# A change to a kernel

A Trainium2 kernel in raw Bass. Each change is traced through the code before it is run; then its result is given, and at the end why.

## The inputs

From the reference program:

~~~python
D_MODEL = 1024
BATCH = 1
SEQ = 1024
DEPTH = 2
N_A = DEPTH // 2
N_B = DEPTH - N_A
EPS = 1e-6
NH_A = 4
DV_A = D_MODEL // NH_A
DQK_A = DV_A // 2
CHUNK = 64
GATE_CAP = 15.0
QK_W = NH_A * DQK_A
V_W = NH_A * DV_A
IN_A = 2 * QK_W + 2 * V_W + 2 * NH_A
NH_B = 16
KVH_B = 2
GRP_B = NH_B // KVH_B
DH_B = 64
WINDOW = 128
BLK = WINDOW
D_FF = ((8 * D_MODEL // 3 + 255) // 256) * 256
kernel_name = "yoco_mlstm_swa_sink_hybrid"
_drawn_inputs = setup_inputs
def setup_inputs(seed: int = 0) -> dict:
    key = jax.random.key(seed)
    ks = jax.random.split(key, 24)
    f32 = jnp.float32
    nrm = lambda k, shape, scale: jax.random.normal(k, shape, f32) * scale
    b_i = nrm(ks[4], (N_A, NH_A), 0.1)
    b_f = 3.0 + nrm(ks[5], (N_A, NH_A), 0.5)
    return {
        "x": nrm(ks[0], (BATCH, SEQ, D_MODEL), 1.0),
        "a_norm": 1.0 + nrm(ks[1], (N_A, D_MODEL), 0.02),
        "a_w_in": nrm(ks[2], (N_A, D_MODEL, IN_A), D_MODEL ** -0.5),
        "a_b_gates": jnp.concatenate([b_i, b_f], axis=-1),
        "a_head_norm": 1.0 + nrm(ks[3], (N_A, V_W), 0.02),
        "a_w_out": nrm(ks[6], (N_A, V_W, D_MODEL), V_W ** -0.5),
        "kv_norm": 1.0 + nrm(ks[7], (D_MODEL,), 0.02),
        "w_kv": nrm(ks[8], (D_MODEL, 2 * KVH_B * DH_B), D_MODEL ** -0.5),
        "b_kv": nrm(ks[9], (2 * KVH_B * DH_B,), 0.02),
        "b_norm": 1.0 + nrm(ks[10], (N_B, D_MODEL), 0.02),
        "b_w_q": nrm(ks[11], (N_B, D_MODEL, NH_B * DH_B), D_MODEL ** -0.5),
        "b_b_q": nrm(ks[12], (N_B, NH_B * DH_B), 0.02),
        "b_sinks": nrm(ks[13], (N_B, NH_B), 0.5),
        "b_w_out": nrm(ks[14], (N_B, NH_B * DH_B, D_MODEL), (NH_B * DH_B) ** -0.5),
        "b_b_out": nrm(ks[15], (N_B, D_MODEL), 0.02),
        "ffn_norm": 1.0 + nrm(ks[16], (DEPTH, D_MODEL), 0.02),
        "w_gate_up": nrm(ks[17], (DEPTH, D_MODEL, 2 * D_FF), D_MODEL ** -0.5),
        "w_down": nrm(ks[18], (DEPTH, D_FF, D_MODEL), D_FF ** -0.5),
        "final_norm": 1.0 + nrm(ks[19], (D_MODEL,), 0.02),
    }
def setup_inputs(seed=0):
    import zlib
    import numpy as np
    out = dict(_drawn_inputs(seed))
    spreads = {}
    factors = {'a_head_norm': 5.13,
     'kv_norm': 8.0,
     'b_kv': 25.358,
     'b_norm': 8.0,
     'b_b_q': 8.0,
     'b_sinks': 64.0,
     'b_b_out': 26.237,
     'ffn_norm': 3.032,
     'final_norm': 8.04}
    for name, (base, spread) in spreads.items():
        noise = np.random.default_rng([zlib.crc32(name.encode()), seed]).standard_normal(out[name].shape)
        drawn = base * np.exp(spread * noise) if base else spread * noise
        out[name] = __import__('jax').numpy.asarray(drawn.astype(out[name].dtype))
    for name, factor in factors.items():
        out[name] = (out[name] * factor).astype(out[name].dtype)
    return out
~~~

## The kernel

This version passes the check below. Parts that the changes do not touch are left out, as marked.

~~~python
from contextlib import ExitStack
import concourse.bass as bass
from concourse import mybir
F32 = mybir.dt.float32
F32R = mybir.dt.float32r
U32 = mybir.dt.uint32
ALU = mybir.AluOpType
ACT = mybir.ActivationFunctionType
AX_X = mybir.AxisListType.X
P = 128
EPS = 1e-6
GATE_CAP = 15.0
NH_A = 4
NH_B = 16
DH_B = 64
RAW = 3
RING = 6
# ... lines 18 to 23 stand in the diff
BANK_4567 = {4: 1, 5: 1, 6: 1, 7: 1}
BANK_45 = {4: 1, 5: 1}
BANK_67 = {6: 1, 7: 1}
NORM = {0: 4, 1: 4, 2: 4, 3: 4}
# ... lines 28 to 30 left out
    for stage in stages:
# ... lines 32 to 34 left out
class BankUses:
    def __init__(self):
        self.before = [0] * 8
# ... lines 38 to 43 left out
    def stage(self, uses):
        base = {b: self.so_far(b) for b in uses}
        for b, n in uses.items():
            self.before[b] += n
        return base
# ... lines 49 to 55 left out
NQ = 7
# ... lines 57 to 64 left out
        self.index, self.layer, self.part, self.number, self.slot = index, layer, part, number, slot
# ... lines 66 to 75 left out
        self.rows = ()
class Unit:
    def __init__(self, base, turn=0):
        if isinstance(turn, int):
# ... lines 80 to 86 stand in the diff
        return Unit(self.base + k, self.turn)
def yoco_kernel(nc, x, a_norm, a_w_in, a_b_gates, a_head_norm, a_w_out, kv_norm, w_kv, b_kv,
                b_norm, b_w_q, b_b_q, b_sinks, b_w_out, b_b_out, ffn_norm, w_gate_up, w_down,
                final_norm, out):
    _, S, D = x.shape
    KT = D // P
    TT = S // P
# ... lines 94 to 96 left out
    DV = D // NH_A
    DQK = DV // 2
    assert S == 1024 and D == 1024 and DQK == P and FT % 2 == 0 and TT == 8 and KT == 8
    QK_SCALE = float(DQK) ** -0.5
# ... lines 101 to 112 stand in the diff
    items, rows, runs, run_rows = [], [], [[], []], [[], []]
    preps, load_at = [[], []], {}
    for l in range(2):
        def add_item(kind, width):
            it = Item(len(items), kind, l, width)
            items.append(it)
            runs[l].append(it)
            return it
        def add_row(part, number, slot):
            r = Resident(len(rows), l, part, number, slot)
# ... lines 123 to 192 left out
    def refill_needs(it, q):
        before = items[it.n - 1]
# ... lines 195 to 224 left out
    with ExitStack() as ctx:
        base = (nc.sbuf_base + 31) // 32 * 32
        KB = 1024
        TILE = 4 * KB
        o_xh, o_xl = base, base + 8 * TILE
        o_raw = o_xl + 8 * TILE
        o_ring = o_raw + RAW * TILE
        o_X = o_ring + 2 * RING * TILE
        o_R = o_X + 8 * TILE
        o_T = o_R + 8 * TILE
        o_C = o_T + 4 * TILE + 64
        def at(name, shape, off, dt=F32):
            return nc.alloc_sbuf_tensor_at(name, shape, dt, offset=off)
# ... lines 238 to 242 left out
        X = at("X", [P, TT, D], o_X)
        yT = at("yT", [P, KT, S], o_R)
# ... lines 245 to 297 left out
        qe = at("q_e_inter", [P, S], o_T + 2 * TILE)
        cols = at("gate_cols", [P, TT, 3, NH_A], o_T + 3 * TILE)
        decay = at("decay", [P, NH_A * TT], o_T + 3 * TILE + 512)
        hsq = at("h_sumsq", [P, 3, TT], o_T + 3 * TILE + 1024)
        dn = at("den", [P, TT, 3], o_T + 3 * TILE + 1280)
        hjunk = at("h_squares", [P, DV], o_T + 3 * TILE + 2048)
        G = at("gate_stack", [P, S], o_T)
        negm = at("neg_M", [NH_A, S], o_T + TILE)
        einter = at("e_inter", [NH_A, S], o_T + 2 * TILE)
        chunk_mask = at("chunk_mask", [NH_A, S], o)
# ... lines 308 to 317 stand in the diff
        key_lo = at("key_w_lo", [P, 1024], o_R + 7 * TILE, F32R)
        off = [o_C]
        def const(name, shape, dt=F32):
            n = 4
            for s in shape[1:]:
                n *= s
            t = at(name, shape, off[0], dt)
            off[0] += (n + 31) // 32 * 32
            assert off[0] <= nc.sbuf_usable_end
            return t
        ident = const("ident", [P, P])
        mask_neg = const("mask_neg", [P, P])
        keep_le = const("keep_le", [P, P])
        keepT_cur = const("keepT_cur", [P, P])
        keepT_prev = const("keepT_prev", [P, P])
        neghalf = const("neghalf", [P, TT])
        ssq = const("ssq", [P, TT])
        ms = const("ms", [P, TT])
        rstd = const("rstd", [P, TT])
        hn = const("head_norm", [P, KT])
        bgate = const("b_gates", [P, 2])
        mprev = const("m_prev", [NH_A, 3, TT])
        gcol = const("gain_cols", [P, 5, KT])
        bkv = const("b_kv", [P, 2])
# ... lines 342 to 348 stand in the diff
        raw_loaded = [sem(f"raw_loaded{r}") for r in range(RAW)]
        gate_w_cleared, gate_w_loaded = sem("gate_w_cleared"), sem("gate_w_loaded")
        unit_gained = sem("unit_gained")
        hi_ready, lo_ready = sem("hi_ready"), sem("lo_ready")
        unit_begun = sem("unit_begun")
        bank_full = [sem(f"bank_full{b}") for b in range(8)]
        bank_free = [sem(f"bank_free{b}") for b in range(8)]
# ... lines 356 to 363 left out
        ssum, hi_s, loA, loS = sem("stream_sums"), sem("stream_hi"), sem("stream_lo_plain"), sem("stream_lo_sums")
# ... lines 365 to 392 left out
        bout_loaded, bout_added = sem("bout_loaded"), sem("bout_added")
        scores_ready, probsT_ready, oT_ready = sem("scores_ready"), sem("probsT_ready"), sem("oT_ready")
        blank_set, sink_set, prev_copied, merged, negmax_ready = (
            sem("blank_set"), sem("sink_set"), sem("prev_copied"), sem("merged"), sem("negmax_ready"))
        probs_ready, rcp_ready, probs_scaled, pt_ready, oT_copied = (
            sem("probs_ready"), sem("rcp_ready"), sem("probs_scaled"), sem("pt_ready"), sem("oT_copied"))
# ... lines 399 to 411 left out
        def load_form(eng, r, q):
            if q == 0 and r.prep is None:
                done = 2 * r.number + (r.part == "down") + 1
                for b in range(3):
                    eng.wait_ge(head_stored[b], 16 * (3, 2, 2)[b] * done)
            if q == 0 and r.prep is not None:
                for b in range(2):
                    eng.wait_ge(prep_stored[b], staged(NQ * r.prep + NQ - 1, b))
            eng.dma_start(forms[:, r.slot, q].bitcast(F32), scr_w[r.layer, r.index % (4 + FP), q]).then_inc(row_in[q], 16)
# ... lines 421 to 470 left out
        def _(sp):
# ... lines 472 to 481 left out
            def load_head(h, turn, units=range(6)):
                first = [h * DQK, NH_A * DQK + h * DQK, 2 * NH_A * DQK + h * DV, 2 * NH_A * DQK + h * DV + P,
# ... lines 484 to 592 left out
            def store_prep(j, q):
                r, k = prep_rows[j], NQ * j + q
                sp.wait_ge(prep_lo, k + 1)
                sp.dma_start(scr_w[r.layer, r.index % (4 + FP), q], prep_out[k % 2][:].bitcast(F32)).then_inc(prep_stored[k % 2], 16)
# ... lines 597 to 610 left out
            def run(l):
# ... lines 612 to 614 left out
                for it in its:
# ... lines 616 to 619 left out
                    if i + 2 < len(its):
                        nxt = its[i + 2]
                        if i < 6 or i >= 8:
                            stream_used(it)
# ... lines 624 to 630 stand in the diff
                                    sp.wait_ge(y_stored[j], 32 * NH_A)
                            else:
                                sp.wait_ge(oT_stored, 32 * PAIRS)
                        if nxt.kind == "down":
# ... lines 635 to 695 left out
            sp.wait_ge(lo_ready, U_KV)
            sp.wait_ge(unit_begun, U_KV - 1)
# ... lines 698 to 706 left out
            for q in range(3, NQ):
                load_form(sp, out_rows[1], q)
# ... lines 709 to 711 left out
            for u in range(PAIRS):
                un = Unit(U_Q + u)
                raw_is_free(un)
                if u == 0:
                    sp.wait_ge(prod, NQ * last_of_run[0].n + un.raw + 1)
                dst = raw[:, un.raw, :].rearrange("p (k a d) -> p k a d", k=KT, a=2)
# ... lines 718 to 724 stand in the diff
            sp.wait_ge(oT_stored, 32 * 6)
            for i in range(2):
# ... lines 727 to 736 stand in the diff
        @block.gpsimd
        def _(pool):
            pool.memset(raw[:, 0, :], 0.0).then_inc(gate_w_cleared, 1)
            pool.memset(neghalf[:], -0.5).then_inc(const_step, 1)
            pool.memset(ident[:], 0.0).then_inc(const_step, 1)
            pool.memset(mask_neg[:], 0.0).then_inc(const_step, 1)
            for t in (keep_le, keepT_cur, keepT_prev):
# ... lines 744 to 761 left out
            def gain(u):
# ... lines 763 to 769 left out
                pool.tensor_tensor(v, v, g, ALU.mult).then_inc(unit_gained, 1)
# ... lines 771 to 791 left out
            def stream_sums(it, between=None):
# ... lines 793 to 796 left out
                if local(it) == 0:
                    pool.wait_ge(unit_begun, (U_KV, UNITS)[it.layer] - 1)
# ... lines 799 to 810 left out
            def stream_lo(it, q):
                m = mats[it.width]
                pool.wait_ge(hi_s, NQ * it.n + q + 1)
                pool.tensor_tensor(blocks(m[:, q, 1, :], it.width), stream_source(it, q),
                                   blocks(m[:, q, 0, :].bitcast(F32), it.width), ALU.subtract
                                   ).then_inc(loS, 4 if it.plain else 1)
# ... lines 817 to 895 left out
            pool.wait_ge(lo_ready, u3.n)
            pool.tensor_tensor(wl[:, u3.slot, :], raw[:, u3.raw, :], wh[:, u3.slot, :].bitcast(F32), ALU.subtract
                               ).then_inc(lo_ready, 1)
# ... lines 899 to 946 left out
            for q in SUM_A:
                stream_lo(items[0], q)
# ... lines 949 to 952 left out
            for j in range(1, 2 + PAIRS):
                gain(Unit(U_KV + j))
            pool.wait_ge(scores_ready, 1)
            pool.dma_start(bout[:], b_b_out[0, :].partition_broadcast(P)).then_inc(bout_loaded, 16)
# ... lines 957 to 963 stand in the diff
                stream_lo(runs[1][0], q)
            stream_sums(runs[1][1])
            run(1)
        @block.scalar
        def _(act):
            uses = BankUses()
            def write_hi(u):
# ... lines 971 to 977 stand in the diff
                if norm * TT + t:
                    act.wait_ge(ssq_ready, norm * TT + t)
                act.activation(junk[:], X[:, t, :], ACT.Square, accum_out=ssq[:, t:t + 1]).then_inc(ssq_ready, 1)
            def xt_hi(K, t):
                for j in range(2):
                    b = 2 * (t % 2) + j
                    act.wait_ge(bank_full[b], K[b] + t // 2 + 1)
                    act.activation(xh[:, 4 * j:4 * j + 4, t * P:(t + 1) * P],
                                   ps[:, b, :].rearrange("p (k n) -> p k n", k=4), ACT.Copy
# ... lines 987 to 1006 left out
            def stream_hi(it, q):
                if q in PLAIN_A or it.plain:
                    act.wait_ge(stream_loaded[stream_buffer(it)], stream_arrived[it.n])
                else:
                    act.wait_ge(ssum, 4 * it.n + (0, 1, 3, 3, 4)[SUM_A[q] + 1])
                if local(it):
                    act.wait_ge(prod, refill_needs(it, q))
                w = it.width
                act.activation(blocks(mats[w][:, q, 0, :], w), stream_source(it, q), ACT.Copy
                               ).then_inc(hi_s, 4 if it.plain and q == 3 else 1)
            def square_of(norm, i, t, e):
                act.wait_ge(ssq_ready, norm * TT + 2 * i + e)
                act.activation((junk_p if norm == 2 else junk_s)[:], X[:, t, :], ACT.Square,
                               accum_out=ssq[:, t:t + 1]).then_inc(ssq_ready, 1)
# ... lines 1021 to 1026 left out
            def x_form_hi(l, step, g):
# ... lines 1028 to 1033 left out
                if step == 6:
                    act.wait_ge(prod, NQ * runs[l][8].n + 4)
# ... lines 1036 to 1039 left out
                if g < 2 and step < 4:
                    act.wait_ge(prod, NQ * runs[l][7].n + q + 1)
                act.activation(quarter(g, q, 0), x_form_source(g, step), ACT.Copy).then_inc(done, 1)
# ... lines 1043 to 1048 left out
            def up_out(it, q):
# ... lines 1050 to 1056 left out
                if q == 0:
# ... lines 1058 to 1060 left out
                    act.activation(p11[:], ps[:, a, :], ACT.Copy).then_inc(u_act, 1)
                if q == 1:
# ... lines 1063 to 1065 left out
                    act.activation(p15[:], ps[:, c, :], ACT.Copy).then_inc(u_act, 1)
# ... lines 1067 to 1167 left out
            for half in range(2):
# ... lines 1169 to 1171 left out
                act.activation(ig[:, c], ps[0:NH_A, b, :], ACT.Tanh, scale=1.0 / GATE_CAP,
                               bias=bgate[0:NH_A, 1:2])
                act.activation(fg[:, c], ps[32:32 + NH_A, b, :], ACT.Tanh, scale=1.0 / GATE_CAP,
                               bias=bgate[32:32 + NH_A, 1:2]).then_inc(bank_free[b], 1)
# ... lines 1176 to 1190 left out
            def head(h, turn, first, last=False):
                un = [Unit(U_HEADS + j, turn) for j in range(6)]
# ... lines 1193 to 1196 left out
                for half in range(2):
                    act.wait_ge(bank_full[half], K[half] + 1)
# ... lines 1199 to 1206 left out
                for half in range(2):
                    act.wait_ge(bank_full[2 + half], K[2 + half] + 1)
# ... lines 1209 to 1213 left out
                def v_tiles(t0):
                    K = uses.stage(BANK_4567)
                    for t in range(t0, t0 + 4):
                        b = 4 + t % 4
                        act.wait_ge(bank_full[b], K[b] + 1)
                        act.activation(v1[:, t, 0:DV], ps[:, b, 0:DV], ACT.Copy).then_inc(bank_free[b], 1)
# ... lines 1220 to 1239 left out
                act.activation(flat, flat, ACT.Exp).then_inc(E_ready, 1)
# ... lines 1241 to 1245 left out
                def gate_sigmoid(j, half):
                    b_o = 2 * j + half
                    act.wait_ge(bank_full[b_o], Ko[j][b_o] + 1)
# ... lines 1249 to 1284 left out
            run(0)
            act.wait_ge(prod, NQ * (last_of_run[0].n + 1))
            for j in range(1, LEAD + 2):
# ... lines 1288 to 1336 stand in the diff
            uses = BankUses()
            def write_lo(u):
                if u.base >= UNITS:
                    return
                dve.wait_ge(hi_ready, u.n + 1)
                dve.tensor_tensor(unit_lo(u), unit_raw(u), unit_hi(u).bitcast(F32), ALU.subtract
                                  ).then_inc(lo_ready, 1)
            def mean_square(norm, t):
                dve.wait_ge(ssq_ready, norm * TT + t + 1)
                dve.tensor_scalar(ms[:, t:t + 1], ssq[:, t:t + 1], 1.0 / D, EPS, ALU.mult, ALU.add
# ... lines 1347 to 1376 left out
            def stream_lo(it, q):
                m = mats[it.width]
                if it.plain and q == 1:
                    dve.wait_ge(loS, 4 * it.n)
                dve.wait_ge(hi_s, NQ * it.n + (7 if it.plain and q == 3 else q + 1))
                dve.tensor_tensor(blocks(m[:, q, 1, :], it.width), stream_source(it, q),
                                  blocks(m[:, q, 0, :].bitcast(F32), it.width), ALU.subtract
                                  ).then_inc(loS if it.plain and q == 1 or not it.plain and q in SUM_A else loA,
                                             4 if it.plain and q == 1 else 1)
            def add_product(it, q):
# ... lines 1387 to 1390 left out
                if it.kind == "out" and it.rows[0].number == 0:
                    if l == 0:
                        dve.wait_ge(x_loaded[t], 32)
                    else:
                        dve.wait_ge(bout_added, TT)
# ... lines 1396 to 1401 left out
                before = x4_early[:, c] if it.n == 0 and q in (1, 6) else xv
                dve.tensor_tensor(xv, ps[:, s + BANK_OF[q], :], before, ALU.add).then_inc(d_add, 1)
# ... lines 1404 to 1619 left out
            def head(h, turn, first, last=False):
                un = [Unit(U_HEADS + j, turn) for j in range(6)]
# ... lines 1622 to 1624 left out
                Kq = uses.stage(BANK_01)
# ... lines 1626 to 1668 left out
                for j in range(2):
                    dve.wait_ge(bank_full[2 + j], K[2 + j] + 1)
# ... lines 1671 to 1674 left out
                for j in range(2):
                    dve.wait_ge(bank_full[j], Ks[j] + 1)
# ... lines 1677 to 1687 left out
                for c in range(TT):
# ... lines 1689 to 1694 left out
                    dve.wait_ge(bank_full[b], Ks[b] + i // 4 + 1)
# ... lines 1696 to 1701 left out
                    dve.reciprocal(dn[:, c, 2:3], dn[:, c, 1:2]).then_inc(den_ready, 1)
                    if c < TT - 1:
                        i = 2 * c + 1
                        b = 4 + i % 4
                        dve.wait_ge(bank_full[b], Ks[b] + i // 4 + 1)
# ... lines 1707 to 1709 left out
                        else:
                            dve.scalar_tensor_tensor(new, C[:, c % 2, 0:W1], decay[:, ds(h * TT + c, 1)],
                                                     ps[:, b, 0:W1], ALU.mult, ALU.add).then_inc(bank_free[b], 1)
# ... lines 1713 to 1717 left out
            dve.tensor_scalar(bq[:, 1, :], bq[:, 0, :], ATT_SCALE, None, ALU.mult).then_inc(bq_scaled, 1)
# ... lines 1719 to 1729 left out
            for half in range(2):
                dve.wait_ge(bank_full[half], K[half] + 1)
                dve.tensor_scalar(kTb[:, half * 512:half * 512 + 3 * P], ps[:, half, 0:3 * P], bkv[:, 0:1], None, ALU.add
                                  ).then_inc(bank_free[half], 1)
            dve.wait_ge(bank_full[2], K[2] + 1)
# ... lines 1735 to 1740 left out
            for half in range(2):
                b = 4 + half
                dve.wait_ge(bank_full[b], K[b] + 1)
                dve.tensor_scalar(vT[:, half * 512:(half + 1) * 512], ps[:, b, :], bkv[:, 1:2], None, ALU.add
                                  ).then_inc(bank_free[b], 1)
            uses.stage(BANK_67)
            K = uses.stage(BANK_45)
            for j in range(2):
# ... lines 1749 to 1795 stand in the diff
            uses = BankUses()
            mm = nc.tensor.matmul
            after_pair = [False]
            def begin(first_matmul):
                first_matmul.then_inc(unit_begun, 2 if after_pair[0] else 1)
                after_pair[0] = False
            def three_passes(b, halves, ah, al, bh, bl, start, stop):
                c = [slice(half * 512, (half + 1) * 512) for half in range(2)]
                ms_ = [mm(ps[:, b + half, :], ah, t[:, c[half]], start=start and t is bh, stop=False)
                       for half in halves for t in (bh, bl)]
                ms_ += [mm(ps[:, b + half, :], al, bh[:, c[half]], start=False, stop=stop) for half in halves]
                if stop:
                    for half, m in zip(halves, ms_[-len(halves):]):
                        m.then_inc(bank_full[b + half], 1)
                return ms_[0]
            def columns(u, b0, K, between=None):
                pe.wait_ge(lo_ready, u.n + 1)
                for half in range(2):
                    pe.wait_ge(bank_free[b0 + half], K[b0 + half])
# ... lines 1815 to 1818 left out
            def column_step(u, b0, halves, k):
                w = slice(k * P, (k + 1) * P)
                m0 = three_passes(b0, halves, unit_hi(u)[:, w], unit_lo(u)[:, w],
                                  xh[:, k, :], xl[:, k, :], k == 0, k == KT - 1)
                if k == 0 and halves[0] == 0:
                    begin(m0)
            def x_transposes(norm, K, t):
                pe.wait_ge(xs_ready, norm * TT + t + 1)
                for j in range(2):
# ... lines 1828 to 1833 left out
                    m.then_inc(bank_full[b], 1)
            def end_of_norm(norm, Kn, u):
                K = uses.stage(BANK_45)
                for half in range(2):
                    if half == 0:
                        pe.wait_ge(lo_ready, u.n + 1)
# ... lines 1840 to 1848 left out
            def operands(it, q):
# ... lines 1850 to 1854 left out
                if it.opens_chunk:
                    pe.wait_ge(row_in[q], 16 * (it.rows[-1].index + 1))
# ... lines 1857 to 1859 left out
            def bank_is_read(it, q):
                before = items[it.n - 2] if local(it) >= 2 else None
                if OPENS[q] and before is not None:
                    if before.up:
                        pe.wait_ge(u_dve, 5 * up_no[before.n] + {0: 4, 1: 5 if before.plain else 3, 3: 1}[q])
                    else:
                        pe.wait_ge(d_add, NQ * down_no[before.n] + {0: 7, 1: 6, 3: 4}[q])
# ... lines 1867 to 1890 left out
            def plain_item(it):
# ... lines 1892 to 1895 left out
                def block_product(j, groups):
                    slot, block, bank = parts[j]
# ... lines 1898 to 1973 left out
            def head(h, turn, first):
                un = [Unit(U_HEADS + j, turn) for j in range(6)]
# ... lines 1976 to 2011 left out
                for c in range(TT):
                    t = slice(c * P, (c + 1) * P)
                    m = mm(ps[:, c // 4, (c % 4) * P:(c % 4 + 1) * P], kT[:, t], qT[:, t], start=True, stop=True)
                    if c % 4 == 3:
                        m.then_inc(bank_full[c // 4], 1)
                K = uses.stage(BANK_23)
                for c in range(TT):
                    b = 2 + c // 4
                    m = nc.tensor.transpose(ps[:, b, (c % 4) * P:(c % 4 + 1) * P], kT[:, c * P:(c + 1) * P], ident[:])
                    if c % 4 == 3:
                        m.then_inc(bank_full[b], 1)
# ... lines 2023 to 2026 left out
                def chunk(c):
# ... lines 2028 to 2042 left out
                    m.then_inc(bank_full[b], 1)
                    if c < TT - 1:
# ... lines 2045 to 2047 left out
                        mm(ps[:, b, 0:W1], kw[:, c, :], v1[:, c, :], start=True, stop=True
                           ).then_inc(bank_full[b], 1)
# ... lines 2050 to 2061 left out
            pe.wait_ge(lo_ready, key.n + 1)
            pe.wait_ge(d_add, NQ * down_no[last_of_run[0].n])
            pe.wait_ge(s_dve, 12)
            for k in range(KT):
# ... lines 2066 to 2072 left out
                for b in range(2):
                    m = mm(ps[:, b, 0:3 * P], al, xh[:, k, six[b]], start=False, stop=k == KT - 1)
                    if k == KT - 1:
                        m.then_inc(bank_full[b], 1)
# ... lines 2077 to 2086 left out
            m.then_inc(bank_full[2], 1)
# ... lines 2088 to 2092 left out
            def value_transposes(half):
                pe.wait_ge(bank_free[4 + half], K[4 + half])
                for c in range(4):
                    t = 4 * half + c
                    m = nc.tensor.transpose(ps[:, 4 + half, c * P:(c + 1) * P], vT[:, t * P:(t + 1) * P], ident[:])
                m.then_inc(bank_full[4 + half], 1)
            columns(Unit(U_Q), 6, K0, between=lambda i: value_transposes(i - 1) if i in (1, 2) else None)
            Kq = uses.stage({0: PAIRS - 1, 1: PAIRS - 1})
# ... lines 2101 to 2161 stand in the diff
def kernel(**inputs):
    import numpy as _np
    import concourse.bacc as _bacc
    from concourse import mybir as _mybir
# ... lines 2166 to 2177 left out
~~~

## The check

Each version is built for the chip and then run in the instruction-level simulator with its race detector on. The run must end, and the outputs must be finite and agree with the reference within bounds. A version can fail by a data race, a semaphore race, a deadlock, NaN or inf, wrong values, a read of memory that it has not written, or a refusal by the build. The simulator fills memory that was never written with NaN and refuses most reads of bytes that still belong to an earlier tile.

## Change 1, to the kernel above

~~~diff
--- before.py
+++ after.py
@@ -18,6 +18,9 @@
 LEAD = 4
 XS = 4
 NEG = -1e30
+FIRST_QUERY = 1 + 6 * NH_A + 2
+QUERY_SLOT = (2, 3, 4, 5, 0, 2, 3, 4)
+QUERY_AHEAD = 4
 BANK_01 = {0: 1, 1: 1}
 BANK_23 = {2: 1, 3: 1}
 BANK_012 = {0: 1, 1: 1, 2: 1}
@@ -80,7 +83,7 @@
             base, turn = base + RING * turn, 0
         self.base, self.turn = base, turn
         self.n = base + RING * turn
-        self.slot = (base + 5) % RING
+        self.slot = QUERY_SLOT[base - FIRST_QUERY] if base >= FIRST_QUERY else (base + 5) % RING
         self.raw = base % RAW
         self.in_loop = not isinstance(turn, int)
     def __add__(self, k):
@@ -101,12 +104,22 @@
     ATT_SCALE = float(DH_B) ** -0.5
     PAIRS = NH_B // 2
     HEAD_ROWS = 2 * NH_A - 1
-    STEPS = PAIRS * TT
+    BATCHES = PAIRS * TT // 2
+    OF_PAIR = TT // 2
+    QUERY_STEPS = [(u, half, k) for u in range(1, PAIRS) for half in range(2) for k in range(KT)]
+    def query_done(r):
+        return QUERY_AHEAD + (len(QUERY_STEPS) - QUERY_AHEAD) * min(r + 1, BATCHES - 3) // (BATCHES - 3)
+    def query_steps(r):
+        return QUERY_STEPS[0 if r < 0 else query_done(r - 1):query_done(r)]
+    for u in range(1, PAIRS):
+        for half in range(2):
+            assert query_done(OF_PAIR * u - 2 + 2 * half) >= QUERY_STEPS.index((u, half, KT - 1)) + 1
     U_GATES = 0
     U_HEADS = 1
     U_KV = U_HEADS + 6 * NH_A
     U_Q = U_KV + 2
     UNITS = U_Q + PAIRS
+    assert U_Q == FIRST_QUERY and len(QUERY_SLOT) == PAIRS
     dmas_of = [0 if u == U_GATES else 2 if u >= U_Q else 1 for u in range(UNITS)]
     arrived_at = [16 * sum(dmas_of[v] for v in range(u % RAW, u + 1, RAW)) for u in range(UNITS)]
     gain_of = [0 if u < U_KV else 1 if u < U_Q else 2 for u in range(UNITS)]
@@ -308,10 +321,10 @@
         diff = at("diff_row", [NH_A, S], o + TILE)
         kTb = at("kT_b", [P, S], o_T)
         vb = at("v_b", [P, TT, P], o_T + TILE)
-        PTc = at("probsT_cur", [P, 2, 2, P], o_T + 2 * TILE)
-        PTp = at("probsT_prev", [P, 2, 2, P], o_T + 2 * TILE + 2048)
-        Sm = at("S_merged", [P, 2, 2, P + 1], o_T + 3 * TILE)
-        Pr = at("probs", [P, 2, 2, P + 1], o_T + 3 * TILE + 2080)
+        PTc = at("probsT_cur", [P, 2, 4, P], o_T + 2 * TILE)
+        PTp = at("probsT_prev", [P, 2, 4, P], o_ring + 3 * TILE)
+        Sm = at("S_merged", [P, 2, 4, P + 1], o_T + 3 * TILE)
+        assert o_T + 3 * TILE + 2 * 4 * (P + 1) * 4 <= o_C
         vT = at("vT_b", [P, S], o_R + 7 * TILE)
         key_raw = at("key_w_raw", [P, 1024], o_T + TILE)
         key_hi = at("key_w_hi", [P, 1024], o_T + 3 * TILE, F32R)
@@ -342,7 +355,7 @@
         bq = const("b_q", [P, 2, PAIRS])
         sink = const("sinks", [P, NH_B])
         table_col = const("table_col", [P, 1])
-        st = const("softmax_cols", [P, 4, 3, 2])
+        st = const("softmax_cols", [P, 4, 3, 4])
         ps = ctx.enter_context(nc.psum_tensor("ps", [P, 8, 512], F32))
         def sem(name):
             return ctx.enter_context(nc.semaphore(name))
@@ -624,7 +637,7 @@
                         elif l == 0:
                             sp.wait_ge(y_gated, 4)
                         else:
-                            sp.wait_ge(oT_copied, STEPS)
+                            sp.wait_ge(oT_copied, BATCHES)
                         if nxt.kind == "out" and i == 2:
                             if l == 0:
                                 for j in range(2):
@@ -718,7 +731,7 @@
                 for a in range(2):
                     sp.dma_start(dst[:, :, a], wq[:, :, u, a]).then_inc(raw_loaded[un.raw], 16)
             def store_oT(u):
-                sp.wait_ge(oT_copied, TT * u + TT)
+                sp.wait_ge(oT_copied, OF_PAIR * u + OF_PAIR)
                 store_y(1, u, yT[:, u, :], oT_stored)
             for u in range(6):
                 store_oT(u)
@@ -727,10 +740,14 @@
                 load_stream(runs[1][i])
             sp.wait_ge(lo_ready, UNITS)
             sp.wait_ge(*x_free[1])
+            over_probs = (run_rows[1][0], NQ - 1)
             for q in range(NQ):
                 for r in run_rows[1][0:2]:
-                    load_form(sp, r, q)
+                    if (r, q) != over_probs:
+                        load_form(sp, r, q)
             store_oT(6)
+            sp.wait_ge(oT_ready, BATCHES)
+            load_form(sp, *over_probs)
             store_oT(7)
             run(1)
             sp.wait_ge(out_stored, 16 * TT)
@@ -957,7 +974,7 @@
             pool.wait_ge(bout_loaded, 16)
             pool.wait_ge(xs_ready, 3 * TT)
             for t in range(TT):
-                pool.wait_ge(scores_ready, 6 * t + 4)
+                pool.wait_ge(scores_ready, 3 * t + 2)
                 pool.tensor_tensor(X[:, t, :], X[:, t, :], bout[:], ALU.add).then_inc(bout_added, 1)
             stream_sums(runs[1][0])
             for q in SUM_A:
@@ -971,7 +988,9 @@
                 if u.base >= UNITS:
                     return
                 act.wait_ge(unit_gained, u.n + 1)
-                if u.in_loop or u.n >= RING:
+                if u.base > U_Q + LEAD:
+                    act.wait_ge(unit_begun, u.n - RING + 3)
+                elif u.in_loop or u.n >= RING:
                     act.wait_ge(unit_begun, u.n - RING + 2)
                 act.activation(unit_hi(u), unit_raw(u), ACT.Copy).then_inc(hi_ready, 1)
             def square(norm, t):
@@ -1288,49 +1307,52 @@
                 write_hi(Unit(U_KV + j))
             uses.stage(BANK_012)
             uses.stage(BANK_45)
-            def query_out(u, b0, K, k):
-                for half in range(2):
-                    act.wait_ge(bank_full[b0 + half], K[b0 + half] + k + 1)
-                    if half == 0 and u == PAIRS - 1:
-                        act.wait_ge(bout_added, TT)
-                    act.activation(yT[:, u, half * 512:(half + 1) * 512], ps[:, b0 + half, :], ACT.Identity,
-                                   bias=bq[:, 1, u:u + 1], scale=ATT_SCALE).then_inc(bank_free[b0 + half], 1)
+            def query_half(u, half, b, full):
+                act.wait_ge(bank_full[b], full)
+                if u == PAIRS - 1 and half == 0:
+                    act.wait_ge(bout_added, TT)
+                act.activation(yT[:, u, half * 512:(half + 1) * 512], ps[:, b, :], ACT.Identity,
+                               bias=bq[:, 1, u:u + 1], scale=ATT_SCALE).then_inc(bank_free[b], 1)
             write_hi(Unit(U_Q) + LEAD)
-            write_hi(Unit(U_Q + 1) + LEAD)
             act.wait_ge(bq_scaled, 1)
-            query_out(0, 6, uses.stage(BANK_67), 0)
+            K = uses.stage(BANK_67)
+            for half in range(2):
+                query_half(0, half, 6 + half, K[6 + half] + 1)
             uses.stage(BANK_45)
             Kq = uses.stage({0: PAIRS - 1, 1: PAIRS - 1})
-            for s in range(STEPS + 4):
-                u, n = divmod(s, TT)
-                if 0 <= s - (STEPS - 5) < NQ:
-                    stream_hi(runs[1][0], s - (STEPS - 5))
-                if s < STEPS:
-                    if n == 0 and 0 < u < PAIRS - 1:
-                        write_hi(Unit(U_Q + u + 1) + LEAD)
-                    if n == TT - 1 and u + 1 < PAIRS:
-                        query_out(u + 1, 0, Kq, u)
-                    if s >= 2:
-                        act.wait_ge(probs_ready, s - 1)
-                    if n < 2:
-                        act.activation(Sm[:, s % 2, :, P], sink[:, u::PAIRS], ACT.Copy).then_inc(sink_set, 1)
-                    if n > 0:
-                        act.wait_ge(scores_ready, s + 1)
-                        act.activation(Sm[:, s % 2, :, 0:P], ps[:, 2:4, 0:P], ACT.Copy).then_inc(prev_copied, 1)
-                e = s - 1
-                if 0 <= e < STEPS:
-                    act.wait_ge(negmax_ready, e + 1)
-                    if e >= 2:
-                        act.wait_ge(probsT_ready, e - 1)
-                    for a in range(2):
-                        m = act.activation(Pr[:, e % 2, a], Sm[:, e % 2, a], ACT.Exp, bias=st[:, e % 4, 0, a:a + 1],
-                                           accum_out=st[:, e % 4, 1, a:a + 1])
-                    m.then_inc(probs_ready, 1)
-                e = s - 4
-                if 0 <= e < STEPS:
+            for r in range(BATCHES + 3):
+                u, m = divmod(r, OF_PAIR)
+                if r < BATCHES:
+                    if r >= 2:
+                        act.wait_ge(probsT_ready, r - 1)
+                    act.activation(Sm[:, r % 2, :, P].rearrange("p (a i) -> p a i", a=2),
+                                   sink[:, u::PAIRS].unsqueeze(2).to_broadcast([P, 2, 2]), ACT.Copy).then_inc(sink_set, 1)
+                    act.wait_ge(scores_ready, r + 1)
+                    s0 = 2 + 2 * (r % 2)
+                    first = int(m == 0)
+                    act.activation(Sm[:, r % 2, first::1 + first, 0:P],
+                                   ps[:, s0:s0 + 2, :].rearrange("p a (i c) -> p (a i) c", i=2)[:, first::1 + first, 0:P],
+                                   ACT.Copy).then_inc(prev_copied, 1)
+                    if m == 0 and 0 < u < PAIRS - LEAD:
+                        write_hi(Unit(U_Q + u) + LEAD)
+                    for v, half, k in query_steps(r - 1) if r else ():
+                        if k == KT - 1:
+                            query_half(v, half, half, Kq[half] + v)
+                e = r - 3
+                if 0 <= e < BATCHES:
                     act.wait_ge(oT_ready, e + 1)
-                    act.activation(yT[:, e // TT, (e % TT) * P:(e % TT + 1) * P], ps[:, 6 + e % 2, 0:P], ACT.Copy
-                                   ).then_inc(oT_copied, 1)
+                    ue, me = divmod(e, OF_PAIR)
+                    act.activation(yT[:, ue, 2 * me * P:2 * (me + 1) * P], ps[:, 7, 0:2 * P],
+                                   ACT.Copy).then_inc(oT_copied, 1)
+                if r < BATCHES:
+                    act.wait_ge(negmax_ready, r + 1)
+                    for j in range(4):
+                        act_j = act.activation(Sm[:, r % 2, j], Sm[:, r % 2, j], ACT.Exp, bias=st[:, r % 4, 0, j:j + 1],
+                                               accum_out=st[:, r % 4, 1, j:j + 1])
+                    act_j.then_inc(probs_ready, 1)
+                for q in range(NQ):
+                    if r == BATCHES - 2 + q // 2:
+                        stream_hi(runs[1][0], q)
             run(1)
         @block.vector
         def _(dve):
@@ -1749,47 +1771,48 @@
                 dve.wait_ge(bank_full[4 + j], K[4 + j] + 1)
                 dve.tensor_copy(vb[:, 4 * j:4 * j + 4, :], ps[:, 4 + j, :].rearrange("p (c n) -> p c n", c=4)
                                 ).then_inc(bank_free[4 + j], 1)
-                write_lo(Unit(U_Q + j) + LEAD)
+                if j == 0:
+                    write_lo(Unit(U_Q) + LEAD)
             uses.stage({0: PAIRS - 1, 1: PAIRS - 1})
-            le = keep_le[:].bitcast(U32).unsqueeze(1).to_broadcast([P, 2, P])
-            cur = keepT_cur[:].unsqueeze(1).to_broadcast([P, 2, P])
-            prv = keepT_prev[:].unsqueeze(1).to_broadcast([P, 2, P])
-            for s in range(STEPS + 3):
-                u, n = divmod(s, TT)
-                if s in (STEPS - 3, STEPS, STEPS + 2):
-                    stream_lo(runs[1][0], {STEPS - 3: 0, STEPS: 3, STEPS + 2: 6}[s])
-                if s < STEPS:
-                    if n == 0 and 0 < u < PAIRS - 1:
-                        write_lo(Unit(U_Q + u + 1) + LEAD)
-                    if n == 0:
-                        if s >= 2:
-                            dve.wait_ge(probs_ready, s - 1)
-                        dve.memset(Sm[:, s % 2, :, 0:P], NEG).then_inc(blank_set, 1)
+            le = keep_le[:].bitcast(U32).unsqueeze(1).to_broadcast([P, 4, P])
+            cur = keepT_cur[:].unsqueeze(1).to_broadcast([P, 4, P])
+            prv = keepT_prev[:].unsqueeze(1).to_broadcast([P, 4, P])
+            for r in range(BATCHES + 2):
+                u, m = divmod(r, OF_PAIR)
+                if r < BATCHES:
+                    if m == 0:
+                        if r >= 2:
+                            dve.wait_ge(probsT_ready, r - 1)
+                        dve.memset(Sm[:, r % 2, 0::2, 0:P], NEG).then_inc(blank_set, 1)
                         dve.wait_ge(blank_set, u + 1)
-                    else:
-                        dve.wait_ge(prev_copied, (TT - 1) * u + n)
-                    if n < 2:
-                        dve.wait_ge(sink_set, 2 * u + n + 1)
-                    dve.wait_ge(scores_ready, s + 1)
-                    dve.copy_predicated(Sm[:, s % 2, :, 0:P], le, ps[:, 2:4, P:2 * P]).then_inc(merged, 1)
-                    dve.wait_ge(merged, s + 1)
-                    dve.tensor_reduce(st[:, s % 4, 0], Sm[:, s % 2], AX_X, ALU.max, negate=True).then_inc(negmax_ready, 1)
-                e = s - 2
-                if 0 <= e < STEPS:
-                    b = 4 + e % 2
+                    dve.wait_ge(prev_copied, r + 1)
+                    dve.wait_ge(sink_set, r + 1)
+                    dve.wait_ge(scores_ready, r + 1)
+                    s0 = 2 + 2 * (r % 2)
+                    dve.copy_predicated(Sm[:, r % 2, :, 0:P], le,
+                                        ps[:, s0:s0 + 2, :].rearrange("p a (i c) -> p (a i) c", i=2)[:, :, P:2 * P]
+                                        ).then_inc(merged, 1)
+                    dve.wait_ge(merged, r + 1)
+                    dve.tensor_reduce(st[:, r % 4, 0], Sm[:, r % 2], AX_X, ALU.max, negate=True).then_inc(negmax_ready, 1)
+                    if m == 0 and 0 < u < PAIRS - LEAD:
+                        write_lo(Unit(U_Q + u) + LEAD)
+                e = r - 1
+                if 0 <= e < BATCHES:
                     dve.wait_ge(probsT_ready, e + 1)
                     if e >= 2:
                         dve.wait_ge(oT_ready, e - 1)
-                    pT = ps[:, b, 0:2 * P].rearrange("p (a n) -> p a n", a=2)
+                    pT = ps[:, 6, :].rearrange("p (j n) -> p j n", j=4)
                     dve.tensor_tensor(PTc[:, e % 2], pT, cur, ALU.mult).then_inc(pt_ready, 1)
                     dve.tensor_tensor(PTp[:, e % 2], pT, prv, ALU.mult).then_inc(pt_ready, 1)
-                e = s - 1
-                if 0 <= e < STEPS:
-                    dve.wait_ge(probs_ready, e + 1)
-                    dve.reciprocal(st[:, e % 4, 2], st[:, e % 4, 1]).then_inc(rcp_ready, 1)
-                    dve.wait_ge(rcp_ready, e + 1)
-                    dve.tensor_tensor(Pr[:, e % 2, :, 0:P], Pr[:, e % 2, :, 0:P], st[:, e % 4, 2].unsqueeze(2).to_broadcast([P, 2, P]),
-                                      ALU.mult).then_inc(probs_scaled, 1)
+                if r < BATCHES:
+                    dve.wait_ge(probs_ready, r + 1)
+                    dve.reciprocal(st[:, r % 4, 2], st[:, r % 4, 1]).then_inc(rcp_ready, 1)
+                    dve.wait_ge(rcp_ready, r + 1)
+                    dve.tensor_tensor(Sm[:, r % 2, :, 0:P], Sm[:, r % 2, :, 0:P],
+                                      st[:, r % 4, 2].unsqueeze(2).to_broadcast([P, 4, P]), ALU.mult
+                                      ).then_inc(probs_scaled, 1)
+                if r >= BATCHES - 1:
+                    stream_lo(runs[1][0], 3 * (r - BATCHES + 1))
             run(1)
         @block.tensor
         def _(pe):
@@ -2101,61 +2124,62 @@
             assert uses.before[1] == x_free[1][1]
             for b in range(2, 6):
                 pe.wait_ge(bank_free[b], uses.before[b])
-            for s in range(STEPS + 3):
-                u, n = divmod(s, TT)
-                if s < STEPS:
-                    if s == 0:
-                        pe.wait_ge(lo_ready, U_Q + 2)
-                        for half in range(2):
-                            pe.wait_ge(bank_free[half], Kq[half])
-                        for k in range(2):
-                            column_step(Unit(U_Q + 1), 0, (0, 1), k)
-                        for half in range(2):
-                            pe.wait_ge(bank_free[6 + half], uses.before[6 + half])
-                    elif n == 0:
-                        pe.wait_ge(bank_free[1], Kq[1] + u)
-                    if s:
-                        pe.wait_ge(merged, s)
-                    c0 = 0 if n else P
-                    for a in range(2):
-                        r = slice(a * DH_B, (a + 1) * DH_B)
-                        m = mm(ps[:, 2 + a, c0:2 * P], yT[r, u, n * P:(n + 1) * P],
-                               kTb[r, (n - 1) * P + c0:(n + 1) * P], start=True, stop=True)
-                    m.then_inc(scores_ready, 1)
-                    if s and u + 1 < PAIRS and n < TT - 1:
-                        un = Unit(U_Q + u + 1)
-                        if n == 0:
-                            pe.wait_ge(lo_ready, un.n + 1)
-                            for half in range(2):
-                                pe.wait_ge(bank_free[half], Kq[half] + u)
-                        for k in ((0, 1) if n == 0 else (n + 1,)):
-                            column_step(un, 0, (0, 1), k)
-                e = s - 2
-                if 0 <= e < STEPS:
-                    b = 4 + e % 2
-                    pe.wait_ge(probs_scaled, e + 1)
-                    if e >= 2:
-                        pe.wait_ge(pt_ready, 2 * (e - 1))
-                    for a in range(2):
-                        m = nc.tensor.transpose(ps[:, b, a * P:(a + 1) * P], Pr[:, e % 2, a, 0:P], ident[:])
-                    m.then_inc(probsT_ready, 1)
-                e = s - 3
-                if 0 <= e < STEPS:
-                    ne, b = e % TT, 6 + e % 2
-                    if e >= 2:
-                        pe.wait_ge(oT_copied, e - 1)
-                    pe.wait_ge(pt_ready, 2 * (e + 1))
+            def out_values(e):
+                for i in range(2):
+                    ne = 2 * (e % OF_PAIR) + i
+                    c = slice(i * P, (i + 1) * P)
                     for a in range(2):
                         d = slice(a * DH_B, (a + 1) * DH_B)
-                        m = mm(ps[d, b, 0:P], vb[:, ne, d], PTc[:, e % 2, a], start=True, stop=ne == 0)
+                        p = mm(ps[d, 7, c], vb[:, ne, d], PTc[:, e % 2, 2 * a + i], start=True, stop=ne == 0)
                     if ne:
                         for a in range(2):
                             d = slice(a * DH_B, (a + 1) * DH_B)
-                            m = mm(ps[d, b, 0:P], vb[:, ne - 1, d], PTp[:, e % 2, a], start=False, stop=True)
-                    m.then_inc(oT_ready, 1)
-            pe.wait_ge(oT_copied, STEPS)
-            pe.wait_ge(merged, STEPS)
-            pe.wait_ge(pt_ready, 2 * STEPS)
+                            p = mm(ps[d, 7, c], vb[:, ne - 1, d], PTp[:, e % 2, 2 * a + i], start=False, stop=True)
+                p.then_inc(oT_ready, 1)
+            def query_columns(r):
+                for v, half, k in query_steps(r):
+                    un = Unit(U_Q + v)
+                    if k == 0:
+                        pe.wait_ge(lo_ready, un.n + 1)
+                        pe.wait_ge(bank_free[half], Kq[half] + v - 1)
+                    column_step(un, 0, (half,), k)
+            for r in range(BATCHES + 2):
+                u, m = divmod(r, OF_PAIR)
+                if r < BATCHES:
+                    if r == 0:
+                        query_columns(-1)
+                        for half in range(2):
+                            pe.wait_ge(bank_free[6 + half], uses.before[6 + half])
+                    elif m in (0, 2) and u:
+                        pe.wait_ge(bank_free[m // 2], Kq[m // 2] + u)
+                    if r >= 2:
+                        pe.wait_ge(merged, r - 1)
+                    for i in range(2):
+                        n = 2 * m + i
+                        c0 = 0 if n else P
+                        for a in range(2):
+                            d = slice(a * DH_B, (a + 1) * DH_B)
+                            p = mm(ps[:, 2 + 2 * (r % 2) + a, i * 2 * P + c0:(i + 1) * 2 * P], yT[d, u, n * P:(n + 1) * P],
+                                   kTb[d, (n - 1) * P + c0:(n + 1) * P], start=True, stop=True)
+                    p.then_inc(scores_ready, 1)
+                    query_columns(r)
+                e = r - 1
+                if 0 <= e < BATCHES:
+                    pe.wait_ge(probs_scaled, e + 1)
+                    if e:
+                        pe.wait_ge(pt_ready, 2 * e)
+                    for j in range(4):
+                        p = nc.tensor.transpose(ps[:, 6, j * P:(j + 1) * P], Sm[:, e % 2, j, 0:P], ident[:])
+                    p.then_inc(probsT_ready, 1)
+                e = r - 2
+                if 0 <= e < BATCHES:
+                    if e:
+                        pe.wait_ge(oT_copied, e)
+                    pe.wait_ge(pt_ready, 2 * (e + 1))
+                    out_values(e)
+            pe.wait_ge(oT_copied, BATCHES)
+            pe.wait_ge(merged, BATCHES)
+            pe.wait_ge(pt_ready, 2 * BATCHES)
             run(1)
 _INS = ['x', 'a_norm', 'a_w_in', 'a_b_gates', 'a_head_norm', 'a_w_out', 'kv_norm', 'w_kv', 'b_kv', 'b_norm',
         'b_w_q', 'b_b_q', 'b_sinks', 'b_w_out', 'b_b_out', 'ffn_norm', 'w_gate_up', 'w_down', 'final_norm']
~~~

### Trace

1. The hunks, in order.
   - Constants: FIRST_QUERY=27, QUERY_SLOT, QUERY_AHEAD=4.
   - `Unit.slot` is remapped for query units.
   - STEPS=64 becomes BATCHES=32 with OF_PAIR=4, plus `query_done` and `query_steps`.
   - PTc, PTp and Sm are resized, PTp moves into the ring, and Pr goes.
   - `st` gains a fourth column.
   - SP: `oT_copied` counts change, and one form load (`over_probs`) is delayed.
   - Pool: `scores_ready` thresholds become 3t+2.
   - ACT: the `write_hi` wait, `query_half` and the batch loop change.
   - DVE: `write_lo` and its loop change.
   - PE: the loop changes, with scores in banks 2-5, transposes in 6, values in 7 and queries in 0-1.

2. Query schedule. There are 7·2·8=112 steps. `query_done` gives -1→4, 0→7, 1→11, 2→15, 3→18, 4→22, 26→104, 28→112. The asserts hold: u=1 has 15≥8 and 22≥16; u=4 has 59≥56 and 67≥64; u=7 has 104≥104 and 112≥112. Half 0 of pair u is therefore issued by batch 4u-2 and evacuated by ACT by iteration 4u-1. PE waits for it at r=4u with `bank_free[0]` ≥ Kq+u. Half 1 is evacuated by iteration 4u+1, before PE's wait at r=4u+2.

3. Can reuse of bank 0 or 1 block PE? Step (2,0,0) has index 16 and falls in r=3. Its bank was filled by index 7 in r=1 and is drained in ACT iteration 2. Step (2,1,0) has index 24 and falls in r=5; index 15 was issued in r=3 and drained in iteration 4. The same half returns 9 indices later, with 3 or 4 steps per batch, so at least two batches lie between. Of PE's work, ACT's drain needs only what is already issued. No cycle forms here.

4. Weight slots. The old formula gives units 27..31 slots 2,3,4,5,0, which agrees with QUERY_SLOT. Unit 32 now takes slot 2 (from unit 27), 33 takes 3 (from 28), 34 takes 4 (from 29). `act.wait_ge(unit_begun, u.n - RING + 3)` for n=32 is 29: unit 28 has begun, so 27 is over, since the Trainium skill's TensorE page has matmuls start and complete in program order. The waits for 33 and 34 are 30 and 31, equally exact. A half-1 step does not increment `unit_begun`, because `column_step` calls `begin` only with `halves[0] == 0`. Units 29 and 30 begin in r=3 and r=7, before ACT iterations 8 and 12 ask. DVE's `write_lo` follows `hi_ready`, so the low half inherits the order.

5. Raw buffers. Pool gains units up to 34 before it waits on scores. Unit 34's raw slot is 1, last used by unit 31, whose low part is written at j==0. Units 32 and 33 need units 29 and 30, which are earlier. The removal of the early `write_hi(Unit(U_Q + 1) + LEAD)` starves nobody.

6. Score banks. Batch r uses banks 2+2(r%2) and the next. PE waits for `merged` ≥ r-1, meaning batch r-2 is merged; the DVE merge waited for `prev_copied`, so both readers of those banks are finished. ACT and DVE never read the pair together, since DVE waits for `prev_copied` r+1 while PE writes the other pair. For m=0, ACT copies j=1,3 and the memset fills j=0,2, so the unwritten PSUM columns of n=0 are not read. The grouped view has strides 512 and 256, which merge into one four-entry dimension.

7. Sm is now both score and probability buffer. Is in-place Exp or slot reuse exposed? Exp waits for `negmax_ready`, which follows merge and sink. At r+2, ACT and DVE wait for `probsT_ready` ≥ r+1, so the transposes have read it. That count also implies `probs_scaled` and `probs_ready`, which orders the sink column against the old Exp. Size is 2·4·129·4=4128 bytes against 4160 before o_C. Its first writers follow the bank 4-7 evacuations, hence the key matmuls over `key_hi`.

8. Banks 6 and 7. Transposes of e wait for `pt_ready` 2e, and values wait for `oT_copied` e. At r=0 PE waits for banks 6 and 7 to be free. PTc and PTp slots are rewritten after `oT_ready` e-1. In bank 7, each i group finishes before the next start flag clears bits; the two a halves lie in different quadrants, which the Trainium skill's PSUM page treats as independent zero regions.

9. Deadlock trip at r. PE transposes r-1, needing DVE's scaling from iteration r-1. ACT copies values r-3, issued in PE iteration r-1. DVE then waits for probabilities r, whose Exp follows that copy. PE's values r-2 need the copy of r-3, and no wait on them precedes it. At r=32 and 33 PE drains values 30 and 31, ACT drains at 33 and 34, and DVE applies the last masks at 32. All loops end.

10. PTp sits at o_ring+3·TILE, 4096 bytes, exactly one tile. Who else owns it? The layout of `wh` and `wl` is in omitted lines. QUERY_SLOT leaves slot 1 unused after unit 26, and tile 3 is slot 1's low half if slots are interleaved. PTp's first write follows PE's value columns. If forms begin at o_raw, form slot 0, q=6 is this tile (3 raw + 3 ring), matching `over_probs`. SP loads it only after `oT_ready` 32, when all PTp reads are over.

11. Delaying that load inverts two increments of `row_in[6]`. Can a wait be met by the wrong one? The wait is on `it.rows[-1].index + 1`. The old code already had both rows' loads in flight on this semaphore with no wait between, and DMA completion is unordered, as the Trainium skill's DMA page says. A wait for row 0 alone would have been ambiguous already, so the printed pattern points to a threshold covering both. The omitted row lists would settle it fully.

12. Pool's bias add ends at `scores_ready` 23, while ACT overwrites pair 7 in iteration 27 after `bout_added`. Stream high parts start at r=30, after the last query evacuation at r=29. DVE lows 0,3,6 at r=31,32,33 need `hi_s` 1,4,7, issued by ACT at r=30,31,33. Pool's sums wait for `unit_begun` 34; unit 34 now occupies slot 4, and the sums' address is omitted. Nothing printed shows an overlap.

13. The riskiest new access is PTp in the ring, closed against the form load by `sp.wait_ge(oT_ready, BATCHES)` and against weights by QUERY_SLOT. The residual doubt is the hidden ring layout and row grouping. The printed lines forecast a pass.

Verdict before the run: it passes the check (chance of passing: 80 in 100).

### Result

The version passed the check. It also gave the right result on a Trainium2 chip.

## Why change 1 passed

A near version failed with a data race:

~~~text
PsumBankConflict: PSUM bank conflict (core 0): PE WRITE(ps) and the earlier Activation READ(ps) both use PSUM bank 7, partitions 0-31, and nothing orders them: the earlier instruction is Activation instruction #998 and engine PE is only synchronized with Activation instructions through #995.
Prior Instruction I-6343 : ACT Activation wait:S[oT_ready]>=1 out=[dt.float32@yT_54_set:[[8192, 128], [1, 256]]] in=[dt.float32@ps_set+3584:[[4096, 128], [1, 256]], 0, 1, 0] func=ActivationFunctionType.Copy  update:S[oT_copied]++1
[cut]
~~~

From that version to this one:

~~~diff
--- before.py
+++ after.py
@@ -1343,5 +1343,5 @@
                     act.wait_ge(oT_ready, e + 1)
                     ue, me = divmod(e, OF_PAIR)
-                    act.activation(yT[:, ue, 2 * me * P:2 * (me + 1) * P], ps[:, 7, (e % 2) * 2 * P:(e % 2 + 1) * 2 * P],
+                    act.activation(yT[:, ue, 2 * me * P:2 * (me + 1) * P], ps[:, 7, 0:2 * P],
                                    ACT.Copy).then_inc(oT_copied, 1)
                 if r < BATCHES:
@@ -1814,5 +1814,4 @@
                 if r >= BATCHES - 1:
                     stream_lo(runs[1][0], 3 * (r - BATCHES + 1))
-            stream_lo(runs[1][0], NQ - 1)
             run(1)
         @block.tensor
@@ -2129,5 +2128,5 @@
                 for i in range(2):
                     ne = 2 * (e % OF_PAIR) + i
-                    c = slice((e % 2) * 2 * P + i * P, (e % 2) * 2 * P + (i + 1) * P)
+                    c = slice(i * P, (i + 1) * P)
                     for a in range(2):
                         d = slice(a * DH_B, (a + 1) * DH_B)
@@ -2175,12 +2174,8 @@
                 e = r - 2
                 if 0 <= e < BATCHES:
-                    if e >= 2:
-                        pe.wait_ge(oT_copied, e - 1)
+                    if e:
+                        pe.wait_ge(oT_copied, e)
                     pe.wait_ge(pt_ready, 2 * (e + 1))
                     out_values(e)
-            e = BATCHES - 1
-            pe.wait_ge(oT_copied, e - 1)
-            pe.wait_ge(pt_ready, 2 * (e + 1))
-            out_values(e)
             pe.wait_ge(oT_copied, BATCHES)
             pe.wait_ge(merged, BATCHES)
~~~

The tightest place is bank 7, where PE writes the attention values and ACT copies them out. Before batch e, PE runs `if e:` and `pe.wait_ge(oT_copied, e)`, so the copy of batch e-1 is complete before the bank is written again.

The near version alternated two 256-column halves of bank 7. In the loop it waited only under `if e >= 2:` with `oT_copied, e - 1`. At e=1 there was no such wait. Each later batch waited only for the copy of e-2. The addresses were disjoint, but the bank and partitions were the same.

The message names Activation #998: it waits for `oT_ready` >= 1 and reads `ps_set+3584`. Since 3584 = 7·512 is the start of bank 7 and `oT_ready` >= 1 means e = 0, this is the copy of batch 0. The unnamed PE write is likely a value matmul of batch 1.

The deciding rule is stated by the message and by the Trainium skill's PSUM page: two engines on one bank × quadrant must be ordered, whatever columns they touch. Single buffering with the stricter count orders both directions, because ACT reads only after `act.wait_ge(oT_ready, e + 1)`. No cycle results: at PE's r, the awaited copy is of batch r-3, issued one PE iteration earlier, and ACT makes that copy before it waits for `negmax_ready` r+1.

The trace in hindsight. The forecast was right. Step 8 holds the deciding fact, "values wait for `oT_copied` e", but never tests ACT against PE by bank and quadrant. Step 9 correctly closes the deadlock that the stricter wait could cause. Step 13 instead calls PTp the riskiest access.

Step 3's "at least two batches lie between" is false: index 7 is issued in r=1 and index 16 in r=3, so only batch 2 lies between. ACT drains in iteration 2, so the conclusion stands. Step 1's "`st` gains a fourth column" is also false: its last dimension grows from 2 to 4, two more columns, one for each of the four score tiles of a batch.

Steps 10 and 11 guessed at the omitted ring layout and row lists, step 12 at the sums' address. The pass shows the checker found no fault in them, without confirming the guessed layout. The chip result was right as well.

To carry over. When a change moves a producer and a reader on different engines into two halves of one PSUM bank, or back out of them, check that each write waits for the immediately preceding read of that bank × quadrant, since disjoint columns give no protection.
